# A change to a kernel

A Trainium2 kernel in raw Bass. Each change is traced through the code before it is run; then its result is given, and at the end why.

## The inputs

From the reference program:

~~~python
D_MODEL = 2048
BATCH = 1
SEQ = 256
DEPTH = 1
DEC_BATCH = 8
DEC_SEQ = 4
PAST_LEN = 2048
PAGE_SIZE = 128
N_BRANCH = 3
BRANCH_W = 3 * D_MODEL // 8
DK_A = 128
DV_A = 128
H_A = BRANCH_W // DV_A
CONV_W = 4
CHUNK_A = 64
DK_B = 64
DV_B = 128
H_B = BRANCH_W // DV_B
GLA_RANK = 16
GLA_NORMALIZER = 16.0
CHUNK_B = 16
N_C = 64
H_C = BRANCH_W // N_C
DECAY_LORA = 64
AAA_LORA = 64
GATE_LORA = 128
GN_EPS = 64e-5
D_FF = 5504
NORM_EPS = 1e-6
QKV_A = 2 * H_A * DK_A + H_A * DV_A
A_COLS = (QKV_A, H_A * DV_A, H_A, H_A)
B_COLS = (H_B * DK_B, H_B * DK_B, H_B * DV_B, H_B * DV_B, GLA_RANK)
C_COLS = (BRANCH_W, BRANCH_W, BRANCH_W, DECAY_LORA, AAA_LORA, GATE_LORA)
N_A = sum(A_COLS)
N_B = sum(B_COLS)
N_CC = sum(C_COLS)
N_GATE = N_BRANCH * D_MODEL
IN_COLS = (N_A, N_B, N_CC, N_GATE)
N_IN = sum(IN_COLS)
kernel_name = 'hybrid_gdn_gla_rwkv7_macaron_step'
~~~

The reference program's inputs, by name, type and shape:

~~~text
x_prompt: float32 [1, 256, 2048]
x_sample: float32 [8, 4, 2048]
state_gdn: float32 [1, 8, 6, 128, 128]
state_gdn_conv: float32 [1, 8, 3, 2304]
state_gla: float32 [1, 8, 6, 64, 128]
state_rwkv: float32 [1, 8, 12, 64, 64]
state_rwkv_shift: float32 [1, 8, 1, 2560]
w_in: float32 [1, 2048, 14108]
conv_a: float32 [1, 4, 2304]
a_log: float32 [1, 6]
dt_bias: float32 [1, 6]
gdn_norm: float32 [1, 128]
gla_gk_up: float32 [1, 16, 384]
gla_gk_bias: float32 [1, 384]
gla_norm: float32 [1, 128]
rwkv_mu: float32 [1, 2560]
rwkv_w0: float32 [1, 768]
rwkv_w_up: float32 [1, 64, 768]
rwkv_a0: float32 [1, 768]
rwkv_a_up: float32 [1, 64, 768]
rwkv_g_up: float32 [1, 128, 768]
rwkv_k_k: float32 [1, 768]
rwkv_k_a: float32 [1, 768]
rwkv_r_k: float32 [1, 768]
rwkv_ln_w: float32 [1, 768]
rwkv_ln_b: float32 [1, 768]
w_branch: float32 [1, 3, 768, 2048]
w_out: float32 [1, 2048, 2048]
norm_ff1: float32 [1, 2048]
w_ff1_up: float32 [1, 2048, 11008]
w_ff1_down: float32 [1, 5504, 2048]
norm_mix: float32 [1, 2048]
norm_ff2: float32 [1, 2048]
w_ff2_up: float32 [1, 2048, 11008]
w_ff2_down: float32 [1, 5504, 2048]
norm_final: float32 [2048]
~~~

## The kernel

This version passes the check below. Parts that the changes do not touch are left out, as marked.

~~~python
import math
from contextlib import ExitStack
import concourse.bass as bass
from concourse import mybir
F32 = mybir.dt.float32
F32R = mybir.dt.float32r
ALU = mybir.AluOpType
ACT = mybir.ActivationFunctionType
ADD, SUB, MUL = ALU.add, ALU.subtract, ALU.mult
P = 128
D = 2048
KD = D // P
TP, NSEQ, TS = 256, 8, 4
NT = TP + NSEQ * TS
FF = 5504
FT = FF // P
HALVES = (22, 21)
BW = 768
BT = BW // P
# ... lines 20 to 25 left out
CP, CL, CS = 32, 64, TS
BLOCKS = ((0, 128, CP), (128, 128, CP), (256, 32, CS))
GAP = 3
SEQW = TP + GAP
PW = SEQW + NSEQ * (TS + GAP)
CW = (TP // CP) * (CP + 1) + NSEQ * (CS + 1)
CWL = (TP // CL) * (CL + 1) + NSEQ * (CS + 1)
RING = 4
SLOT = 1024
AHEAD = 2
R_FF1, R_MIX, R_FF2, R_FIN, R_MU, R_W0, R_A0, R_KK, R_KA, R_RK, R_LNW, R_LNB, R_GDN, R_GLA = (
    0, 16, 32, 48, 64, 84, 90, 96, 102, 108, 114, 120, 126, 127)
R_BIAS = 72
def plan():
    ph = []
    def add(name, per_body, times, groups):
        ph.append(dict(name=name, n=per_body, times=times, groups=groups))
    def ff(f):
        for h, tiles in enumerate(HALVES):
# ... lines 45 to 49 left out
    add("low", 4, 1, 1)
    add("inC", 8, 5, 2)
    add("inA", 8, 6, 2)
# ... lines 53 to 59 stand in the diff
    for p in ph:
        p["base"] = list(use)
        p["per"] = [len(range(q, p["n"], RING)) for q in range(RING)]
        p["group0"] = group
        use = [u + p["times"] * c for u, c in zip(use, p["per"])]
        group += p["times"] * p["groups"]
# ... lines 66 to 77 stand in the diff
        base = (nc.sbuf_base + 63) // 64 * 64
        class Map:
            def __init__(self, at, end):
                self.at, self.end = (at + 31) // 32 * 32, end
            def __call__(self, name, shape, dt=F32):
                t = nc.alloc_sbuf_tensor_at(name, shape, dt, offset=self.at)
                n = 4
                for s in shape[1:]:
                    n *= s
                self.at += (n + 31) // 32 * 32
                assert self.at <= self.end, (name, self.at, self.end)
                return t
        fixed = Map(base, nc.sbuf_usable_end)
        x = fixed("x", [P, KD, NT])
        xh = fixed("xh", [P, KD, NT], F32R)
        xl = fixed("xl", [P, KD, NT], F32R)
# ... lines 94 to 115 left out
        arena0 = fixed.at
        y_at = nc.sbuf_usable_end // 64 * 64 - 3 * BT * NT * 4
# ... lines 118 to 120 left out
        stage = Map(arena0, nc.sbuf_usable_end)
        xrow = stage("xrow", [P, 3, D])
        prow = stage("prow", [P, 2, P])
# ... lines 124 to 133 stand in the diff
        work = tmp("work", [P, 2, NT])
        prodt = tmp("prodt", [P, 2, NT])
# ... lines 136 to 147 stand in the diff
            if name not in sems:
                sems[name] = ctx.enter_context(nc.semaphore(name))
            return sems[name]
        landed = [sem(f"landed{q}") for q in range(RING)]
        hi_ready = [sem(f"hi_ready{q}") for q in range(RING)]
        lo_ready = [sem(f"lo_ready{q}") for q in range(RING)]
        multiplied = [sem(f"multiplied{q}") for q in range(RING)]
        acc_empty = sem("acc_empty")
        gate_ready = sem("gate_ready")
# ... lines 157 to 161 left out
        w_branch = i["w_branch"][0].rearrange("b (k p) n -> p b k n", p=P)
# ... lines 163 to 165 left out
        def source(name, s, it):
# ... lines 167 to 176 left out
            if name.startswith("in"):
                g = 8 if name.endswith("t") else 2 * it + s // 4
                c0 = {"A": 0, "B": COL_B, "C": COL_C}[name[2]]
                return w_in[:, k:k + 4, bass.ds(g * 256 + c0, 256)], 4
            if name == "out":
# ... lines 182 to 189 stand in the diff
        def ahead(p, s, it):
            s += AHEAD
            if s < p["n"]:
                return s % RING, use(p, s, it)
# ... lines 194 to 213 left out
        def woven_units(engine, units):
            at = woven.get(engine, 0)
# ... lines 216 to 218 left out
        def next_slots(engine, upto):
            at = slots_split.get(engine, 0)
# ... lines 221 to 224 left out
        def sp_program(sp):
            for b, (t0, n, _) in enumerate(BLOCKS):
                src = i["x_prompt"][0][t0:t0 + n] if b < 2 else i["x_sample"].rearrange("b t d -> (b t) d")
                sp.dma_start(xrow[0:n, b, :], src).then_inc(sem("x_landed"), 16)
            for name in ORDER:
                p = PLAN[name]
                def body(it):
                    for s in range(p["n"]):
                        q = s % RING
                        src, kk = source(name, s, it)
                        if kk > 1 and len(src.shape) == 4:
                            dst = raw[:, q, :].rearrange("p (k c n) -> p k c n", k=kk, c=2)
# ... lines 237 to 242 left out
                        else:
                            dst = raw[:, q, 0:kk * 256].rearrange("p (k n) -> p k n", k=kk)
                            parts = [(dst[:, a:b, :], src[:, a:b, :]) for a, b in ((kk // 2, kk), (0, kk // 2))]
# ... lines 246 to 258 stand in the diff
                for b, (t0, n, _) in enumerate(BLOCKS):
                    dst = o["y_prompt"][0][t0:t0 + n] if b < 2 else o["y_sample"].rearrange("b t d -> (b t) d")
                    sp.wait_ge(sem("rows_out"), 3 * kq + b + 1)
                    sp.dma_start(dst[:, cols], xrow[0:n, b, cols]).then_inc(sem("stored"), 16)
            sp.wait_ge(sem("stored"), 12 * 16)
# ... lines 264 to 268 left out
        def pe_program(pe):
            def three(out, q, col, rh, rl, start, stop):
                w, wl = hi[:, q, col:col + P], lo[:, q, col:col + P]
                pe.matmul(out, w, rh, start=start, stop=False)
                pe.matmul(out, w, rl, start=False, stop=False)
                return pe.matmul(out, wl, rh, start=False, stop=stop)
            def phase(name):
                p = PLAN[name]
                down, br = name.startswith("down"), name == "branch"
                if not (down or name.startswith("up") and name != "up00" and name != "up10"):
                    pe.wait_ge(acc_empty, p["group0"])
                def body(it):
                    for s in range(p["n"]):
                        q = s % RING
                        pe.wait_ge(lo_ready[q], use(p, s, it) + 2)
                        if down:
                            f, h = int(name[4]), int(name[5])
                            pe.wait_ge(hid_lo, f * FT + h * HALVES[0] + s + 1)
                            for pos, pair in enumerate(down_pairs(h)):
                                if s == 0:
                                    pe.wait_ge(acc_empty, it * 4 + (p["group0"] + pos - 3))
# ... lines 290 to 296 left out
                        size = 2 if br else 4
                        g, r = s // size, s % size
                        G = it * p["groups"] + (p["group0"] + g)
                        if r == 0:
                            pe.wait_ge(acc_empty, G - 1)
                        if s < 4 and name in NORMED:
                            pe.wait_ge(sem("xn_ready"), KD * NORMED.index(name) + 4 * (s + 1))
# ... lines 304 to 316 stand in the diff
                                for c in range(2):
                                    mm = three(ps[:, g % 2 * 2 + c, 0:NT], q,
                                               (2 * k + c) * P, xh[:, 4 * r + k, :], xl[:, 4 * r + k, :],
                                               r == 0 and k == 0, r == 3 and k == 3)
                        mm.then_inc(multiplied[q], 1)
                        if late(name, it, s):
                            pe_norm(pe, NORMED.index(name))
                turns(pe, p, body)
# ... lines 325 to 332 stand in the diff
                        if n:
                            pe.wait_ge(sem("first_kept"), n)
                        else:
                            pe.wait_ge(acc_empty, G)
                    if k == 2 and r == 0:
# ... lines 338 to 347 stand in the diff
            pe_setup(pe)
# ... lines 349 to 370 left out
        def pe_setup(pe):
            for q in range(RING):
                pe.nop().then_inc(multiplied[q], 1)
# ... lines 374 to 388 left out
        def pe_norm(pe, n):
            for k in range(KD):
                pe.wait_ge(sem("sq_ready"), n * KD + k + 1)
                pe.matmul(ps[:, 7, 0:NT], ones[:, :], sq[:, k % 2, :], start=k == 0,
                          stop=k == KD - 1).then_inc(sem("sq_used"), 1)
        def act_program(act):
            def split(place):
# ... lines 396 to 398 left out
                act.activation(hi[:, q, :], raw[:, q, :], ACT.Copy).then_inc(hi_ready[q], 1)
            def phase(name):
                p = PLAN[name]
                size = {"up": 4, "do": p["n"], "br": 2}.get(name[0:2], 4)
                def body(it):
                    for s in range(p["n"]):
# ... lines 405 to 410 stand in the diff
                        G = it * p["groups"] + (p["group0"] + g)
                        if name.startswith("up"):
                            if late(name, it, s):
                                act_root(act, NORMED.index(name))
                            f, h = int(name[2]), int(name[3])
                            F = f * FT + h * HALVES[0] + (HALVES[h] - 1 if name.endswith("t") else it * 2 + g)
                            act.wait_ge(sem("gate_scaled"), F + 1)
                            act.activation(work[:, 1, :], work[:, 0, :], ACT.Silu).then_inc(gate_ready, 1)
                            act.wait_ge(sem("prod_ready"), F + 1)
# ... lines 420 to 432 stand in the diff
                for j, k in woven_units("act", units):
                    name, it, s = WOVEN_SLOTS[j]
# ... lines 435 to 443 stand in the diff
                    if c == 0:
                        act.wait_ge(sem("first_full"), n + 1)
                        if n:
                            act.wait_ge(sem("kept_stored"), 16 * n)
                        else:
                            act.wait_ge(sem("consts"), 2)
                    else:
                        act.wait_ge(multiplied[q], use(p, s, it) + 2)
                    done = acc_empty if c else sem("first_kept")
                    if name == "inA":
                        act.activation(kept[:, c, GAP:SEQW], ps[:, 6 + c, 0:TP], ACT.Copy)
                        act.activation(kept[:, c, SEQW:PW].rearrange("p (b t) -> p b t", t=GAP + TS)[:, :, GAP:],
                                       ps[:, 6 + c, TP:NT].rearrange("p (b t) -> p b t", t=TS),
                                       ACT.Copy).then_inc(done, 1)
                    else:
                        act.activation(kept[:, c, 0:NT], ps[:, 6 + c, 0:NT], ACT.Copy).then_inc(done, 1)
                    if c == 0:
                        continue
                    act.wait_ge(sem("first_kept"), n + 1)
                    if name == "inA":
# ... lines 464 to 471 stand in the diff
            def weave_split(upto):
                for j in next_slots("act", upto):
                    name, it, s = WOVEN_SLOTS[j]
                    split(ahead(PLAN[name], s, it))
# ... lines 476 to 495 left out
        def act_split(act, src, dst, n, done):
            for k in range(n):
                act.activation(dst[:, k, :], src[:, k, :], ACT.Copy).then_inc(done, 1)
        def act_setup(act):
            pass
        def act_norm(act, n):
            groups = (2, PLAN["low"]["group0"], PLAN["up10"]["group0"],
                      PLAN[LAST]["group0"] + 8)[n]
            act.wait_ge(acc_empty, groups)
            if n == 0:
                act.wait_ge(sem("x_copied"), 12)
            def high(k):
                act.wait_ge(sem("normed_ready"), n * KD + k + 1)
                act.activation(xh[:, k, :], normed[:, k % 2, :], ACT.Copy).then_inc(sem("xn_hi"), 1)
# ... lines 510 to 521 left out
        def act_square(act, n, k):
            if n or k > 1:
                act.wait_ge(sem("sq_used"), n * KD + k - 1)
# ... lines 525 to 531 left out
        def dve_program(dve):
            def split(place):
                q, u = place
                dve.wait_ge(hi_ready[q], u + 1)
                dve.tensor_tensor(lo[:, q, :], raw[:, q, :], hi[:, q, :].bitcast(F32),
                                  SUB).then_inc(lo_ready[q], 1)
            def phase(name):
                p = PLAN[name]
                size = {"up": 4, "do": p["n"], "br": 2}.get(name[0:2], 4)
                def body(it):
                    for s in range(p["n"]):
# ... lines 543 to 548 stand in the diff
                        G = it * p["groups"] + (p["group0"] + g)
                        if name.startswith("up"):
# ... lines 551 to 558 left out
                            dve.tensor_tensor(prodt[:, 0, :], ps[:, g % 2 * 2 + 1, 0:NT], rstd[:, :],
                                              MUL).then_inc(acc_empty, 1)
                            dve.wait_ge(acc_empty, G + 1)
                            dve.wait_ge(gate_ready, F + (KD // 2 * f + 1))
# ... lines 563 to 565 left out
                            dve.tensor_tensor(hidl[:, bass.ds(m, 1), :], prodt[:, 1:2, :],
                                              hidh[:, bass.ds(m, 1), :].bitcast(F32),
                                              SUB).then_inc(hid_lo, 1)
                        elif name.startswith("down"):
                            for pos, j in enumerate(down_pairs(int(name[5]))):
# ... lines 571 to 575 left out
                                dve.scalar_tensor_tensor(xx, ps[:, 2 * j:2 * j + 2, 0:NT], 0.5, xx,
                                                         MUL, ADD).then_inc(acc_empty, 1)
                        elif name == "out":
                            dve.wait_ge(multiplied[q], use(p, s, it) + 2)
                            xx = x[:, bass.ds((it * 2 + g) * 2, 2), :]
                            dve.tensor_tensor(xx, ps[:, g % 2 * 2:g % 2 * 2 + 2, 0:NT], xx,
                                              ADD).then_inc(acc_empty, 1)
                        elif name == "low":
                            dve.wait_ge(multiplied[q], use(p, s, it) + 2)
                            dve.tensor_copy(low[:, :, :], ps[:, 0:2, 0:NT]).then_inc(acc_empty, 1)
                        elif name.startswith("in"):
# ... lines 587 to 590 left out
                            for c in range(2):
                                cp = dve.tensor_copy(
                                    proj[:, bass.ds(m + c, 1), SEQW:PW].rearrange(
                                        "p o (b t) -> p (o b) t", t=GAP + TS)[:, :, GAP:],
# ... lines 595 to 621 stand in the diff
                    if k == 3:
                        weave_split(j + 1)
# ... lines 624 to 653 left out
        def dve_setup(dve):
            for q in range(RING):
                dve.nop().then_inc(lo_ready[q], 1)
            dve.wait_ge(sem("par_turned"), 1)
            dve.tensor_copy(par1[:, :], ps[:, 0, 0:P]).then_inc(acc_empty, 1)
            dve.tensor_copy(par2[:, 0:75], ps[:, 1, 0:75]).then_inc(acc_empty, 1)
# ... lines 660 to 666 left out
        def dve_norm(dve, n):
            if n in (1, 3):
                dve_root(dve, n)
            elif n:
                dve.wait_ge(acc_empty, PLAN["up10"]["group0"])
            else:
                dve.wait_ge(sem("x_copied"), 12)
            gain = (R_FF1, R_MIX, R_FF2, R_FIN)[n]
            for k in range(KD):
# ... lines 676 to 680 left out
                if k > 1:
                    dve.wait_ge(sem("xn_ready"), n * KD + k - 1)
# ... lines 683 to 692 left out
        def dve_root(dve, n):
            dve.wait_ge(sem("sq_used"), KD * (n + 1))
# ... lines 695 to 714 left out
            def need(self, step, by=1):
                self.needed[step] = self.needed.get(step, 0) + by
                self.eng.wait_ge(sem(step), self.needed[step])
# ... lines 718 to 724 left out
        proj = Map(arena0, y_c)("proj", [P, 24, PW])
        NEG = -math.exp(-0.5)
        def kind(b, long=CL):
# ... lines 728 to 791 left out
        def region(r, n, m, rows=None):
            rows = slice(0, n) if rows is None else rows
# ... lines 794 to 866 left out
        def dve_solve(dve, t, n, weave):
# ... lines 868 to 906 left out
            e.link(dve.tensor_tensor(T("tt"), region(2, n, n), T("tt"), ADD))
            e.mark(dve.tensor_copy(T("m16"), region(0, n, n)), "solve_kept")
            weave(next(units))
# ... lines 910 to 919 stand in the diff
            pool.dma_start(wloraC[0:64, :], i["rwkv_w_up"][0]).then_inc(sem("lora_landed"), 16)
# ... lines 921 to 926 left out
            pool.nop().then_inc(sem("shift_stored"), 1)
            stored = 2
            ts = tC[1]
            for g in range(2):
# ... lines 931 to 935 left out
                pool.wait_ge(sem("out_stored"), 16 * stored)
                pool.nop().then_inc(sem("C_states_stored"), 1)
# ... lines 938 to 943 left out
            for p in range(BT):
# ... lines 945 to 952 left out
                pool.wait_ge(sem("out_stored"), 16 * stored)
                pool.nop().then_inc(sem("C_so8_stored"), 1)
            e.need("C_recurred")
            pool.dma_start(gupC[:, :], i["rwkv_g_up"][0]).then_inc(sem("gup_landed"), 16)
            stored = pool_A(pool, e, stored)
            stored = pool_B(pool, e, stored)
        def pe_mixC(pe, weave):
            e = on(pe, "pe_chain")
            pe.wait_ge(acc_empty, PLAN["inA"]["group0"])
# ... lines 962 to 1128 left out
        def cums(cs, p0, b, tiles=3, long=CL):
# ... lines 1130 to 1273 left out
                        e.link(dve.tensor_tensor(A("rr"), r_, A("rr"), MUL))
# ... lines 1275 to 1294 left out
                        e.link(dve.tensor_tensor(t["qk"][0:n, 3 * par:3 * par + 3, :], parity(0, par, n, n), mb("ui"), MUL))
# ... lines 1296 to 1350 left out
                            e.mark(dve.tensor_tensor(t["vm"][:, :, :], bc(t["vT"][0:32, p, :], 1, NSEQ), sm, MUL), "ss_v_kept")
# ... lines 1352 to 1402 left out
            dve.nop().then_inc(sem("mixer_done"), 1)
# ... lines 1404 to 1442 left out
            pool.wait_ge(sem("mixer_done"), 1)
            pool.dma_start(rowsA[0:24, :], i["state_gdn_conv"][0].rearrange("b j n -> (b j) n")).then_inc(sem("a_landed"), 16)
            pool.wait_ge(sem("kept_stored"), 16 * GROUPS_A)
# ... lines 1446 to 1464 left out
        def sample_states(pool, e, stored, t, count, tag, src, dst, held=2):
            def load(h):
                pool.dma_start(t["s0", h % held][:, :, :], src(h)).then_inc(sem(f"{tag}_s0_{h % held}"), 16)
            load(0)
            load(1)
            if held > 2:
                pool.wait_ge(sem("A_decays_spent"), 1)
                load(2)
            for h in range(count):
                e.need("s_new")
                pool.dma_start(dst(h), t["s0", h % held][:, :, :]).then_inc(sem("out_stored"), 16)
                stored += 1
                pool.wait_ge(sem("out_stored"), 16 * stored)
                if h + held < count:
                    load(h + held)
            pool.nop().then_inc(sem("s_stored"), 1)
            return stored
        def pe_mixA(pe, weave):
# ... lines 1483 to 1503 left out
            for b in range(3):
                m, n, c, nch, t0, _ = kind(b)
                t = tA[b // 2]
                cols = slice(t0, t0 + n)
# ... lines 1508 to 1638 left out
        def dve_mixA(dve, weave):
# ... lines 1640 to 1682 left out
            for b in range(3):
# ... lines 1684 to 1704 left out
                e.link(dve.tensor_copy(R("gc"), ps[0:n, 1, 0:6]))
# ... lines 1706 to 1728 left out
                else:
                    e.mark(dve.tensor_tensor(pairs3(t["wr"][:, :, :], 1), chunks(q_, TS), chunks(t["eg"][:, :, :], TS), MUL), "mats")
                    dve.nop().then_inc(sem("A_decays_spent"), 1)
# ... lines 1732 to 1754 left out
                else:
# ... lines 1756 to 1765 left out
                    for h in range(6):
# ... lines 1767 to 1778 left out
                        weave(U["asso"])
            weave(U["afin"])
            dve.wait_ge(sem("s_stored"), 1)
            dve.nop().then_inc(sem("gate_free"), 1)
# ... lines 1783 to 1812 stand in the diff
            if n == P:
                t["s"] = m("sB", [P, 3, P])
                t["sw"] = m("swB", [P, 3, P])
# ... lines 1816 to 1826 stand in the diff
            for k in range(3):
                pool.dma_start(proj[:, 6 * k:6 * k + 6, 0:NT], projB[:, 6 * k:6 * k + 6, :]).then_inc(sem("projB_landed"), 16)
# ... lines 1829 to 1837 left out
            for par in range(2):
                pool.dma_start(o["gla_p"][0, 0].rearrange("(p r) k v -> r k p v", r=2)[par],
                               tB[0]["s"][64 * par:64 * par + 64, :, :]).then_inc(sem("out_stored"), 16)
            stored += 2
# ... lines 1842 to 1849 stand in the diff
            pe.wait_ge(sem("mixer_done"), 2)
            for p in range(3):
# ... lines 1852 to 1912 left out
            weave(U["bfin"])
            pe_head_norm(e, pe, "B", sqB)
            weave(U["bfin"])
# ... lines 1916 to 1924 stand in the diff
                t = tB[b // 2]
# ... lines 1926 to 1937 left out
                if n == P:
                    for j in range(nch):
                        e.need("sc_os")
                        for par in range(2):
                            ins = act.activation(ybuf[:, YB + par:YB + 6:2, t0 + CP * j:t0 + CP * j + CP],
                                                 ps[:, par, 0:3 * CP].rearrange("p (h t) -> p h t", t=CP), ACT.Copy)
                        e.mark(ins, "sc_o_kept")
                        weave(U["bsco"])
                else:
# ... lines 1947 to 1969 stand in the diff
            e.link(dve.memset(padB[:, :], 0.0))
            e.need("b_consts", 3)
# ... lines 1972 to 1979 left out
            for b in range(3):
                m, n, c, nch, t0, _ = kind(b, CP)
                t = tB[b // 2]
                if b == 2:
                    dve.nop().then_inc(sem("state_whole"), 1)
# ... lines 1985 to 1988 left out
                C = lambda k: chunks(t[k][:, :, :], c)
# ... lines 1990 to 1995 stand in the diff
                if n == P:
                    e.link(dve.scalar_tensor_tensor(A("rr"), q_, 64 ** -0.5, A("rr"), MUL, MUL))
# ... lines 1998 to 2008 left out
                    ins = dve.tensor_tensor(t["qk"][0:n, 3 * par:3 * par + 3, :], parity(0, par, n, n),
                                            bc((upper32 if n == P else m["ui"])[:, :], 1, 3), MUL)
# ... lines 2011 to 2023 left out
                else:
                    for p in range(3):
                        for par in range(2):
                            ins = dve.tensor_tensor(t["vm"][:, par, :, :], bc(t["vT"][0:32, 2 * p + par, :], 1, NSEQ), bc(seqmask[:, :], 2, P), MUL)
# ... lines 2028 to 2039 left out
                        for par in range(2):
                            yy = ybuf[:, YB + 2 * p + par, t0:t0 + n]
                            ins = dve.tensor_tensor(yy, ps[:, 2 + par, 0:32], yy, ADD)
                            if par:
                                e.mark(ins, "ss_s_kept")
# ... lines 2045 to 2061 stand in the diff
                   ("rwkv_a0", R_A0, 6), ("rwkv_k_k", R_KK, 6), ("rwkv_k_a", R_KA, 6),
                   ("rwkv_r_k", R_RK, 6), ("rwkv_ln_w", R_LNW, 6), ("rwkv_ln_b", R_LNB, 6),
                   ("gdn_norm", R_GDN, 1), ("gla_norm", R_GLA, 1)]
        PROWS = len(vectors) + 2
        def pool_program(pool):
# ... lines 2067 to 2086 left out
            pool.nop().then_inc(sem("consts"), 1)
# ... lines 2088 to 2111 left out
            pool.nop().then_inc(sem("consts"), 1)
# ... lines 2113 to 2155 left out
~~~

## The check

Each version is built for the chip and then run in the instruction-level simulator with its race detector on. The run must end, and the outputs must be finite and agree with the reference within bounds. A version can fail by a data race, a semaphore race, a deadlock, NaN or inf, wrong values, a read of memory that it has not written, or a refusal by the build. The simulator fills memory that was never written with NaN and refuses most reads of bytes that still belong to an earlier tile. The race detector takes semaphore waits and drains, with what follows from them, as order. Queue order serves between TensorE's matmuls and transposes, except in the row-tile case below; on another engine it does not order a compute instruction's write after an earlier compute instruction's read, whatever the distance. It also counts as data races, when nothing orders them, two engines on one PSUM bank and 32-partition quadrant, reads included; two matmuls from different row tiles of one tiling mode into one bank and quadrant; and two Pool instructions in which different Q7 cores both read or both write the same 16 partitions, the cores being counted from each operand's start partition. A wait on an engine's compute instruction covers its earlier compute instructions. Most reads of SBUF or PSUM bytes last written under another tensor's name are refused, padding included.

## Change 1, to the kernel above

~~~diff
--- before.py
+++ after.py
@@ -53,7 +53,9 @@
     add("inB", 8, 4, 2)
     add("inBt", 4, 1, 1)
     add("gate", 8, 12, 2)
-    add("branch", 12, 4, 6)
+    add("brC", 8, 2, 4)
+    add("brA", 8, 2, 4)
+    add("branch", 8, 2, 4)
     add("out", 8, 4, 2)
     ff(1)
     use, group = [0] * RING, 2
@@ -66,12 +68,15 @@
     return {p["name"]: p for p in ph}
 PLAN = plan()
 ORDER = list(PLAN)
-WOVEN = ("inA", "inB", "inBt", "gate")
+WOVEN = ("inA", "inB", "inBt", "gate", "brC", "brA")
 WOVEN_SLOTS = [(name, it, s) for name in WOVEN for it in range(PLAN[name]["times"])
                for s in range(PLAN[name]["n"])]
 GROUPS_A = PLAN["inB"]["group0"] - PLAN["inA"]["group0"]
 GROUPS_B = PLAN["gate"]["group0"] - PLAN["inB"]["group0"]
-GROUPS_G = PLAN["branch"]["group0"] - PLAN["gate"]["group0"]
+GROUPS_G = PLAN["brC"]["group0"] - PLAN["gate"]["group0"]
+GROUPS_R = PLAN["branch"]["group0"] - PLAN["brC"]["group0"]
+def slots_of(name):
+    return 2 if name.startswith("br") else 4
 def build(nc, i, o):
     ctx = ExitStack()
     with ctx:
@@ -124,10 +129,14 @@
         ymap = Map(y_at, nc.sbuf_usable_end)
         ybuf = ymap("ybuf", [P, 3 * BT, NT])
         YB, YA, YC = 0, BT, 2 * BT
-        BRANCHES, Y_OF = (0, 2, 1), (YA, YC, YB)
+        BRANCH_OF, Y_OF = {"brC": 2, "brA": 0, "branch": 1}, {"brC": YC, "brA": YA, "branch": YB}
+        Y_ORDER = [Y_OF[name] + k for name in ("brC", "brA", "branch") for k in range(BT)]
         ysp = Map(y_at - 2 * 3 * BT * NT * 4, y_at)
-        yh = ysp("yh", [P, 3 * BT, NT], F32R)
-        yl = ysp("yl", [P, 3 * BT, NT], F32R)
+        ysplit = ysp("ysplit", [P, 2 * 3 * BT, NT], F32R)
+        def y_high(y):
+            return ysplit[:, y if y < BT else y + BT, :]
+        def y_low(y):
+            return ysplit[:, y + BT if y < BT else y + 3 * BT, :]
         mmap = Map(y_at, nc.sbuf_usable_end)
         merged = mmap("merged", [P, KD, NT])
         tmp = Map(hid.at, y_at)
@@ -136,12 +145,14 @@
         sq = tmp("sq", [P, 2, NT])
         rstd = tmp("rstd", [P, NT])
         normed = tmp("normed", [P, 2, NT])
-        bmap = Map(arena0, ysp.at)
-        gates = bmap("gates", [P, 2, 3, 2 * NT])
+        gates = Map(arena0, arena0 + 12 * PW * 4)("gates", [P, 2, 3, 2 * NT])
+        bmap = Map(arena0 + 18 * PW * 4, y_at - 2 * 3 * BT * NT * 4)
+        raws = bmap("raws", [P, 2, 2, 2 * NT])
         gated = bmap("gatedY", [P, 2, NT])
         projA = nc.dram_tensor("projA", (P, 24, PW), F32, kind="Internal").ap()
         projB = nc.dram_tensor("projB", (P, 18, NT), F32, kind="Internal").ap()
         gatesD = nc.dram_tensor("gatesD", (P, 3, KD * NT), F32, kind="Internal").ap()
+        rawsD = nc.dram_tensor("rawsD", (P, 2, KD * NT), F32, kind="Internal").ap()
         ps = ctx.enter_context(nc.psum_tensor("ps", [P, 8, 512], F32))
         sems = {}
         def sem(name):
@@ -182,8 +193,8 @@
                 return w_out[:, k:k + 4, bass.ds((2 * it + s // 4) * 256, 256)], 4
             if name == "gate":
                 return w_in[:, k:k + 4, bass.ds((2 * it + s // 4) * 256 + COL_GATE, 256)], 4
-            pair, n, r = s // 6, BRANCHES[s // 2 % 3], s % 2
-            return w_branch[:, n, 3 * r:3 * r + 3, bass.ds((2 * it + pair) * 256, 256)], 3
+            n, r = BRANCH_OF[name], s % 2
+            return w_branch[:, n, 3 * r:3 * r + 3, bass.ds((4 * it + s // 2) * 256, 256)], 3
         def use(p, s, it):
             q = s % RING
             return it * p["per"][q] + (p["base"][q] + s // RING)
@@ -246,13 +257,6 @@
                         sp.wait_ge(lo_ready[q], use(p, s, it) + 1)
                         for dst, src in parts:
                             sp.dma_start(dst, src).then_inc(landed[q], 16)
-                        if name == "branch" and s % 6 == 3:
-                            pair = s // 6
-                            sp.wait_ge(sem("B_whole"), 1)
-                            sp.wait_ge(sem("kept_stored"), 16 * (GROUPS_A + GROUPS_B + GROUPS_G))
-                            sp.wait_ge(acc_empty, it * 6 + (p["group0"] + 3 * pair - 3))
-                            sp.dma_start(gates[:, pair, :, :],
-                                         gatesD[:, :, bass.ds(it * (4 * NT) + 2 * pair * NT, 2 * NT)]).then_inc(sem("gates_landed"), 16)
                 turns(sp, p, body)
             for kq in range(4):
                 cols = slice(kq * 512, (kq + 1) * 512)
@@ -304,13 +308,13 @@
                         if name == "out" and s < 4:
                             pe.wait_ge(sem("merged_ready"), 2 * s + 2)
                         if br:
-                            y0 = Y_OF[g % 3] + 3 * r
-                            if s < 6:
-                                pe.wait_ge(sem("y_ready"), 3 * (s + 1))
+                            y0 = YB + 3 * r
+                            if s < 2:
+                                pe.wait_ge(sem("y_ready"), 2 * BT + 3 * (s + 1))
                             for k in range(3):
                                 for c in range(2):
                                     mm = three(ps[:, g % 2 * 2 + c, 0:NT], q, (2 * k + c) * P,
-                                               yh[:, y0 + k, :], yl[:, y0 + k, :],
+                                               y_high(y0 + k), y_low(y0 + k),
                                                r == 0 and k == 0, r == 1 and k == 2)
                         else:
                             for k in range(4):
@@ -325,8 +329,9 @@
             def weave(units):
                 for j, k in woven_units("pe", units):
                     name, it, s = WOVEN_SLOTS[j]
-                    p, q, r = PLAN[name], s % RING, s % 4
-                    G = p["group0"] + it * p["groups"] + s // 4
+                    size = slots_of(name)
+                    p, q, r = PLAN[name], s % RING, s % size
+                    G = p["group0"] + it * p["groups"] + s // size
                     n = G - PLAN["inA"]["group0"]
                     c, half = divmod(k, 2)
                     if k == 0 and r == 0:
@@ -338,10 +343,18 @@
                         pe.wait_ge(acc_empty, G)
                     if k == 0:
                         pe.wait_ge(lo_ready[q], use(p, s, it) + 2)
-                    for kk in (2 * half, 2 * half + 1):
-                        mm = three(ps[:, 6 + c, 0:NT], q, (2 * kk + c) * P, xh[:, 4 * r + kk, :],
-                                   xl[:, 4 * r + kk, :], r == 0 and kk == 0, r == 3 and kk == 3)
-                    if k == 1 and r == 3:
+                    if size == 2:
+                        y0 = Y_OF[name] + 3 * r
+                        if it == 0 and s < 2 and k == 0:
+                            pe.wait_ge(sem("y_ready"), Y_ORDER.index(y0) + 3)
+                        for kk in (2,) if half else (0, 1):
+                            mm = three(ps[:, 6 + c, 0:NT], q, (2 * kk + c) * P, y_high(y0 + kk),
+                                       y_low(y0 + kk), r == 0 and kk == 0, r == 1 and kk == 2)
+                    else:
+                        for kk in (2 * half, 2 * half + 1):
+                            mm = three(ps[:, 6 + c, 0:NT], q, (2 * kk + c) * P, xh[:, 4 * r + kk, :],
+                                       xl[:, 4 * r + kk, :], r == 0 and kk == 0, r == 3 and kk == 3)
+                    if k == 1 and r == size - 1:
                         mm.then_inc(sem("first_full"), 1)
                     if k == 3:
                         mm.then_inc(multiplied[q], 1)
@@ -405,6 +418,10 @@
                         q = s % RING
                         if not (name == LAST and it == 1 and s + AHEAD >= p["n"]):
                             split(ahead(p, s, it))
+                        if name == "branch" and s % 2 == 0:
+                            act.wait_ge(sem(f"gates_landed{s // 2 % 2}"), it * 32 + 16 * (s // 4 + 1))
+                            gg = gates[:, s // 2 % 2, :, :]
+                            act.activation(gg, gg, ACT.Sigmoid).then_inc(gate_ready, 1)
                         if (s + 1) % size:
                             continue
                         g = s // size
@@ -420,13 +437,9 @@
                             m = HALVES[int(name[3])] - 1 if name.endswith("t") else it * 2 + g
                             act.activation(hidh[:, bass.ds(m, 1), :], prodt[:, 1:2, :],
                                            ACT.Copy).then_inc(hid_hi, 1)
-                        if name == "branch" and g % 3 == 0:
-                            act.wait_ge(sem("gates_landed"), it * 32 + 16 * (g // 3 + 1))
-                            gg = gates[:, g // 3, :, :]
-                            act.activation(gg, gg, ACT.Sigmoid).then_inc(gate_ready, 1)
-                        if name == "branch" and g % 3 == 2:
-                            act.wait_ge(sem("gated"), it * 4 + 2 * (g // 3 + 1))
-                            pair = bass.ds((it * 2 + g // 3) * 2, 2)
+                        if name == "branch":
+                            act.wait_ge(sem("gated"), it * 4 + (g + 1))
+                            pair = bass.ds((it * 4 + g) * 2, 2)
                             act.activation(xh[:, pair, :], merged[:, pair, :], ACT.Copy).then_inc(sem("merged_hi"), 1)
                 turns(act, p, body, name == LAST)
             def weave(units):
@@ -435,9 +448,10 @@
                     p, q = PLAN[name], s % RING
                     if k == 0:
                         weave_split(j + 1)
-                    if k % 2 == 0 or s % 4 < 3:
+                    size = slots_of(name)
+                    if k % 2 == 0 or s % size < size - 1:
                         continue
-                    g = it * p["groups"] + s // 4
+                    g = it * p["groups"] + s // size
                     G = p["group0"] + g
                     n = G - PLAN["inA"]["group0"]
                     c = k // 2
@@ -464,8 +478,12 @@
                         dst, src = projA[:, 2 * g:2 * g + 2, :], kept[:, :, :]
                     else:
                         m = n - GROUPS_A
-                        dst = (projB[:, 2 * m:2 * m + 2, :] if name != "gate" else
-                               gatesD[:, g // 8, g % 8 * 2 * NT:(g % 8 * 2 + 2) * NT].rearrange("p (c t) -> p c t", c=2))
+                        if name == "gate":
+                            dst = gatesD[:, g // 8, g % 8 * 2 * NT:(g % 8 * 2 + 2) * NT].rearrange("p (c t) -> p c t", c=2)
+                        elif size == 2:
+                            dst = rawsD[:, BRANCH_OF[name] // 2, g * 2 * NT:(g * 2 + 2) * NT].rearrange("p (c t) -> p c t", c=2)
+                        else:
+                            dst = projB[:, 2 * m:2 * m + 2, :]
                         src = kept[:, :, 0:NT]
                     act.wait_ge(acc_empty, G + 1)
                     act.dma_start(dst, src).then_inc(sem("kept_stored"), 16)
@@ -543,6 +561,15 @@
                         q = s % RING
                         if not (name == LAST and it == 1 and s + AHEAD >= p["n"]):
                             split(ahead(p, s, it))
+                        if name == "branch" and s % 2 == 0:
+                            g = s // 2
+                            dve.wait_ge(gate_ready, it * 4 + (FT + g + 1))
+                            dve.wait_ge(sem(f"raws_landed{g % 2}"), it * 32 + 16 * (g // 2 + 1))
+                            rr = raws[:, g % 2, :, :]
+                            dve.tensor_tensor(rr, rr, gates[:, g % 2, 0:3:2, :], MUL).then_inc(sem("raws_gated"), 1)
+                            dve.wait_ge(sem("raws_gated"), it * 4 + (g + 1))
+                            dve.tensor_tensor(merged[:, bass.ds((it * 4 + g) * 2, 2), :].rearrange("p c t -> p (c t)"),
+                                              rr[:, 0, :], rr[:, 1, :], ADD).then_inc(sem("raws_summed"), 1)
                         if (s + 1) % size:
                             continue
                         g = s // size
@@ -595,27 +622,20 @@
                                     ps[:, b + c, TP:NT].rearrange("p (b t) -> p b t", t=TS))
                             cp.then_inc(acc_empty, 1)
                         elif name == "branch":
-                            n, m = g % 3, (it * 2 + g // 3) * 2
                             dve.wait_ge(multiplied[q], use(p, s, it) + 2)
-                            if n == 0:
-                                dve.wait_ge(gate_ready, it * 2 + (FT + g // 3 + 1))
-                            br = ps[:, g % 2 * 2:g % 2 * 2 + 2, 0:NT]
-                            gg = gates[:, g // 3, BRANCHES[n], :].rearrange("p (c t) -> p c t", c=2)
-                            if n == 0:
-                                dve.tensor_tensor(merged[:, bass.ds(m, 2), :], gg, br,
-                                                  MUL).then_inc(acc_empty, 1)
-                            else:
-                                dve.tensor_tensor(gated[:, :, :], gg, br,
-                                                  MUL).then_inc(acc_empty, 1)
-                                dve.wait_ge(acc_empty, G + 1)
-                                mm = merged[:, bass.ds(m, 2), :]
-                                dve.tensor_tensor(mm, mm, gated[:, :, :], ADD).then_inc(sem("gated"), 1)
-                                dve.wait_ge(sem("gated"), it * 4 + (2 * (g // 3) + n))
-                            if n == 2:
-                                dve.wait_ge(sem("merged_hi"), it * 2 + (g // 3 + 1))
-                                pair = bass.ds(m, 2)
-                                dve.tensor_tensor(xl[:, pair, :], merged[:, pair, :], xh[:, pair, :].bitcast(F32),
-                                                  SUB).then_inc(sem("merged_ready"), 1)
+                            m = (it * 4 + g) * 2
+                            gg = gates[:, g % 2, BRANCH_OF[name], :].rearrange("p (c t) -> p c t", c=2)
+                            dve.tensor_tensor(gated[:, :, :], gg, ps[:, g % 2 * 2:g % 2 * 2 + 2, 0:NT],
+                                              MUL).then_inc(acc_empty, 1)
+                            dve.wait_ge(acc_empty, G + 1)
+                            dve.wait_ge(sem("raws_summed"), it * 4 + (g + 1))
+                            mm = merged[:, bass.ds(m, 2), :]
+                            dve.tensor_tensor(mm, mm, gated[:, :, :], ADD).then_inc(sem("gated"), 1)
+                            dve.wait_ge(sem("gated"), it * 4 + (g + 1))
+                            dve.wait_ge(sem("merged_hi"), it * 4 + (g + 1))
+                            pair = bass.ds(m, 2)
+                            dve.tensor_tensor(xl[:, pair, :], merged[:, pair, :], xh[:, pair, :].bitcast(F32),
+                                              SUB).then_inc(sem("merged_ready"), 1)
                 turns(dve, p, body, name == LAST)
             def weave(units):
                 for j, k in woven_units("dve", units):
@@ -910,10 +930,10 @@
             e.need("solve_out")
             e.mark(dve.tensor_tensor(T("tt"), region(2, n, n), T("tt"), ADD), "solve_kept")
             weave(next(units))
-        U = dict(feat=6, hist=16, shift=60, rec=6, bfeat=6, lora=6, lora2=3, kk=8, prod=9, tok=2,
+        U = dict(feat=6, hist=16, shift=40, rec=6, bfeat=9, lora=6, lora2=3, kk=8, prod=9, tok=2,
                  wz=2, z=1, scz=1, sco=2, s0t=2, ssz=1, szt=2, sso=3, s8t=2, fin=4,
-                 conv=4, head=8, hl=8, aba=4, gc=6, aprod=8, az=4, ascz=2, asco=6, assz=1, asso=2,
-                 bgk=20, fin2=15, hn=12, afin=8, afin2=15, bfin=10, bprod=3, bsco=1, bsso=4)
+                 conv=3, head=8, hl=8, aba=4, gc=6, aprod=8, az=4, ascz=2, asco=6, assz=1, asso=2,
+                 bgk=22, fin2=15, hn=12, afin=8, afin2=15, bfin=16, bprod=4, bsco=2, bsso=5)
         def pool_mixers(pool):
             e = on(pool, "pool_chain2")
             pool.wait_ge(acc_empty, PLAN["inC"]["group0"])
@@ -1783,30 +1803,35 @@
             dve_head_norm(e, dve, "A", sqG, zgG[:, :, :], YA, R_GDN)
             weave(U["afin2"])
             dve.nop().then_inc(sem("mixer_done"), 1)
-        def dve_head_norm(e, dve, tag, sq_, gate, y0, gain, meanwhile=None):
+        def dve_head_norm(e, dve, tag, sq_, gate, y0, gain):
             Y = ybuf[:, y0:y0 + 6, :]
             e.mark(dve.tensor_tensor(sq_[:, :, :], Y, Y, MUL), "hn_sq")
-            if meanwhile:
-                meanwhile(0, 2 * BT)
             e.need("fin_rs")
             e.link(dve.scalar_tensor_tensor(Y, Y, par1[:, gain:gain + 1], sq_[:, :, :], MUL, MUL))
             e.link(dve.tensor_tensor(Y, Y, gate, MUL))
         startB = arena0 + 18 * PW * 4
-        mapB = Map(startB, y_at)
+        ys_at = y_at - 2 * 2 * BT * NT * 4
+        mapB = Map(startB, ys_at)
         upper32 = mapB("upper32", [P, P])
         notlead = mapB("notlead", [P, CW])
+        csB_at = mapB.at
         csB = mapB("csB", [P, 3, CW])
+        sqB = Map(startB, ys_at)("sqB", [P, BT, NT])
         startB = mapB.at
-        preB = Map(startB, y_at)
+        preB = Map(startB, ys_at)
         gkupB = Map(y_at - 2048, y_at)("gkupB", [RANK, 384])
         gxB = preB("gxB", [P, 3, NT])
         glB = preB("glB", [P, 3, NT])
         padB = preB("padB", [P, CW])
         def maps_B(n, tag):
-            m = Map(startB, y_at)
-            t = {"qk": m("qk" + tag, [P, 6, n])}
+            m = Map(startB, ys_at)
+            t = {}
             for k in ("dm", "ri", "ki", "kl", "rr"):
                 t[k] = m(k + tag, [P, 3, n])
+            if n < P:
+                m = Map(csB_at, ys_at)
+                t["vm"] = m("vmB", [32, 2, NSEQ, P])
+            t["qk"] = m("qk" + tag, [P, 6, n])
             t["klT"] = m("klT" + tag, [P, 3, P])
             t["vT"] = m("vT" + tag, [P, 6, P])
             t["pl"] = m("pl" + tag, [P, 3, 8])
@@ -1816,11 +1841,9 @@
             else:
                 for k in range(2):
                     t["s0", k] = m(f"s0B{k}", [P, NSEQ, P])
-                t["vm"] = m("vmB", [32, 2, NSEQ, P])
                 t["rr2"] = m("rr2B", [P, 3, 2 * 32])
             return t
         tB = [maps_B(P, "Bp"), maps_B(32, "Bs")]
-        sqB = Map(startB, y_at)("sqB", [P, BT, NT])
         def pool_B(pool, e, stored):
             pool.wait_ge(sem("mixer_done"), 2)
             pool.wait_ge(sem("kept_stored"), 16 * (GROUPS_A + GROUPS_B))
@@ -1842,8 +1865,20 @@
             pool.wait_ge(sem("out_stored"), 16 * stored)
             pool.nop().then_inc(sem("state_stored"), 2)
             rows = lambda x, p: x[0].rearrange("b h k v -> (h k) b v")[p * P:(p + 1) * P]
-            return sample_states(pool, e, stored, tB[1], 3, "B",
-                                 lambda p: rows(i["state_gla"], p), lambda p: rows(o["gla_s"], p))
+            stored = sample_states(pool, e, stored, tB[1], 3, "B",
+                                   lambda p: rows(i["state_gla"], p), lambda p: rows(o["gla_s"], p))
+            pool.wait_ge(sem("gates_free"), 1)
+            pool.wait_ge(sem("kept_stored"), 16 * (GROUPS_A + GROUPS_B + GROUPS_G))
+            for pair in range(KD // 2):
+                if pair > 1:
+                    pool.wait_ge(sem("merged_ready"), pair - 1)
+                cols = slice(2 * pair * NT, 2 * (pair + 1) * NT)
+                pool.dma_start(gates[:, pair % 2, :, :], gatesD[:, :, cols]).then_inc(sem(f"gates_landed{pair % 2}"), 16)
+                if pair == 0:
+                    pool.wait_ge(sem("B_whole"), 1)
+                    pool.wait_ge(sem("kept_stored"), 16 * (GROUPS_A + GROUPS_B + GROUPS_G + GROUPS_R))
+                pool.dma_start(raws[:, pair % 2, :, :], rawsD[:, :, cols]).then_inc(sem(f"raws_landed{pair % 2}"), 16)
+            return stored
         def pe_mixB(pe, weave):
             e = on(pe, "pe_chain")
             pe.wait_ge(sem("gk_landed"), 16)
@@ -1916,9 +1951,12 @@
             e.need("sums_read", 6)
         def act_mixB(act, weave):
             e = on(act, "act_chain")
+            act.wait_ge(sem("mixer_done"), 2)
+            split_y(act, 0, BT)
             e.need("B_gx")
             e.link(act.activation(glB[:, :, :], glB[:, :, :], ACT.Exp, scale=-1.0))
             e.mark(act.activation(glB[:, :, :], glB[:, :, :], ACT.Ln, bias=ones[:, 0:1]), "B_gl")
+            split_y(act, BT, 2 * BT)
             weave(U["bgk"])
             for b in range(3):
                 m, n, c, nch, t0, _ = kind(b, CP)
@@ -1947,23 +1985,26 @@
                     for p in range(3):
                         weave(U["bsso"])
             weave(U["bfin"])
-            e.need("gate_free")
             e.link(act.activation(proj[:, 12:18, 0:NT], proj[:, 12:18, 0:NT], ACT.Silu))
-            split_y(act, Y_ORDER[0:2 * BT])
             act_root_of(e, act, sqB, 1.0 / P, 0, 1)
             weave(U["bfin"])
             act.wait_ge(sem("B_whole"), 1)
-            split_y(act, Y_ORDER[2 * BT:])
-        Y_ORDER = [y + k for y in Y_OF for k in range(BT)]
-        def split_y(act, tiles):
-            for k in tiles:
-                act.activation(yh[:, k, :], ybuf[:, k, :], ACT.Copy).then_inc(sem("y_hi"), 1)
+            split_y(act, 2 * BT, 3 * BT)
+        def split_y(act, k0, k1):
+            for y in Y_ORDER[k0:k1]:
+                act.activation(y_high(y), ybuf[:, y, :], ACT.Copy).then_inc(sem("y_hi"), 1)
+        def rest_y(dve, k0, k1):
+            for k in range(k0, k1):
+                y = Y_ORDER[k]
+                dve.wait_ge(sem("y_hi"), k + 1)
+                dve.tensor_tensor(y_low(y), ybuf[:, y, :], y_high(y).bitcast(F32), SUB).then_inc(sem("y_ready"), 1)
         def dve_mixB(dve, weave):
             e = on(dve, "dve_chain")
             e.need("B_gk")
             for p in range(3):
                 e.link(dve.tensor_scalar(gxB[:, p, :], ps[:, p, 0:NT], par2[:, R_BIAS + p:R_BIAS + p + 1], None, ADD))
             e.mark(dve.scalar_tensor_tensor(glB[:, :, :], gxB[:, :, :], -1.0, gxB[:, :, :], MUL, ALU.max), "B_gx")
+            rest_y(dve, 0, BT)
             weave(U["bgk"])
             e.need("B_gl")
             e.link(dve.scalar_tensor_tensor(gxB[:, :, :], gxB[:, :, :], 0.0, glB[:, :, :], ALU.min, SUB))
@@ -1990,6 +2031,8 @@
                 A = lambda k: t[k][:, :, :]
                 e.link(dve.tensor_tensor(C("dm"), inc, mid, SUB))
                 e.mark(dve.tensor_tensor(C("kl"), end, inc, SUB), "diff")
+                if b == 0:
+                    rest_y(dve, BT, 2 * BT)
                 e.need("B_exps")
                 q_, k_ = proj[:, 0:3, t0:t0 + n], proj[:, 3:6, t0:t0 + n]
                 e.link(dve.scalar_tensor_tensor(A("ri"), q_, 64 ** -0.5, A("ri"), MUL, MUL))
@@ -2045,17 +2088,12 @@
                             else:
                                 e.link(ins)
             weave(U["bfin"])
+            dve.nop().then_inc(sem("gates_free"), 1)
+            dve_head_norm(e, dve, "B", sqB, proj[:, 12:18, 0:NT], YB, R_GLA)
+            weave(U["bfin"])
             dve.wait_ge(sem("s_stored"), 2)
-            dve.nop().then_inc(sem("gate_free"), 1)
-            def rest(k0, k1):
-                for k in range(k0, k1):
-                    y = Y_ORDER[k]
-                    dve.wait_ge(sem("y_hi"), k + 1)
-                    dve.tensor_tensor(yl[:, y, :], ybuf[:, y, :], yh[:, y, :].bitcast(F32), SUB).then_inc(sem("y_ready"), 1)
-            dve_head_norm(e, dve, "B", sqB, proj[:, 12:18, 0:NT], YB, R_GLA, rest)
-            weave(U["bfin"])
             dve.nop().then_inc(sem("B_whole"), 1)
-            rest(2 * BT, 3 * BT)
+            rest_y(dve, 2 * BT, 3 * BT)
             dve.wait_ge(sem("y_ready"), 3 * BT)
         vectors = [("norm_ff1", R_FF1, 16), ("norm_mix", R_MIX, 16), ("norm_ff2", R_FF2, 16),
                    ("norm_final", R_FIN, 16), ("rwkv_mu", R_MU, 20), ("rwkv_w0", R_W0, 6),
~~~

### Trace

1. Hunks in order.
 - `plan`: "branch" 12×4 becomes brC, brA, branch, each 8 slots × 2 turns, 4 groups.
 - WOVEN gains brC and brA; GROUPS_G is re-based, GROUPS_R and `slots_of` are new.
 - `yh`/`yl` become one `ysplit` with `y_high`/`y_low`.
 - `gates` stays at arena0; `raws`, `gated` sit at arena0+18·PW·4; `rawsD` is new.
 - `source` gets new columns; SP loses the gates load.
 - PE: branch and weave read `y_high`/`y_low`, weave into banks 6 and 7.
 - ACT: sigmoid per pair, merged_hi per pair, rawsD store.
 - DVE: raws product and sum, then the B product and add.
 - U counts change; the B maps end at `ys_at`; vmB and sqB move; `gate_free` in B goes; Pool loads gates and raws; y is split early.

2. Counts of groups. Old branch: 4·6 = 24 groups. New: 3·(2·4) = 24. Each phase has 8 slots, 2 per ring position, so `use` advances by 2 per turn. In weave, G = group0 + it·4 + s//2, and n runs on from gate: gate ends at local 23, brC starts at 24. Every woven group gives one `first_full`, one `first_kept`, one `acc_empty` and one `kept_stored` of 16. Consistent with GROUPS_R = 16.

3. Columns and branch numbers. brC reads w_branch 2, brA 0, branch 1, at (4·it+s//2)·256: 0, 256, ..., 1792 over 8 groups. `rawsD[:, BRANCH_OF//2]`: C to 1, A to 0. The product uses `gates[:, ., 0:3:2, :]`, rows 0 and 2, shape [P,2,576], against rr [P,2,576]. A pairs with gate 0 and C with gate 2. The old pairing (0,2,1) with (YA,YC,YB) agrees.

4. PE woven matmuls. For size 2, half 0 takes kk 0,1 and half 1 takes kk 2. Start is at r=0, kk=0, stop at r=1, kk=2. `first_full` comes at k=1, r=1, after kk=2 of c=0. y waits: brC s=0,1 give 3 and 6; brA give 9 and 12; branch gives 15 and 18. Those are exactly the positions in `Y_ORDER` (C, A, B).

5. Could PE wait for y before DVE can make it? `rest_y(dve, 0, BT)` stands before `weave(U["bgk"])`, and `rest_y(dve, BT, 2*BT)` in block 0 before "B_exps". ACT splits the same tiles without waiting on them. A deadlock needs brC (unit 720 on) to fall inside mixer A, or brA (unit 784) before block 0. Visible B counts: bgk 22, bsco 2·8 = 16, bsso 5·3 = 15, bfin at least 32, plus bfeat 9 and bprod 4 repeated; two woven phases need 128 units. The order of magnitude fits brC inside B. The remaining weave calls are left out, so the exact position cannot be added up.

6. ysplit layout, tile 1152 bytes. B high 0..5, B low 6..11; A and C high 12..23, low 24..35. So the A/C part is 24·1152 = 27648 bytes, which is y_at − ys_at. B temporaries stop at ys_at and can meet only B's split, written after `B_whole`, which follows `s_stored` 2.

7. gkupB lies at y_at−2048 to −512, inside tiles 34 and 35 (low C). ACT's early `split_y(0, BT)` writes tiles 18..23 only. DVE writes low C after `e.need("B_gk")`, hence after PE's reads. The early ACT writes follow `mixer_done` 2, which DVE gives after `s_stored` and its head norm. No overlap in time.

8. Sample map, offsets from startB (original). upper32 512, notlead 1216 (CW = 304), so csB is at 1728, then 5376. dm..rr of Bs: 5376 to 7296. vmB: 1728 to 9920, over csB and dm..rr. Is anything there still read when vm is written? cs is consumed by "diff" and the exps; ri and ki by the products behind qk; kl goes to klT, rr to rr2. The copies to klT and rr2 are in left-out lines, so that order is not visible. The exempt tensors (qk, klT, vT, pl, s0, rr2) come after 9920, an arrangement that fits those consumers.

9. s0B0 and s0B1: 15392 to 23584, rr2 to 24352. The old end was 29920, so the map shrank. sqB covers 0 to 6912, clear of s0, so moving `s_stored` behind the head norm leaves no store reading sqB's bytes. PE's vm reads feed the s0 updates that DVE has already awaited. The total against ys_at depends on arena0, whose terms are left out.

10. Removed `e.need("gate_free")` before Silu on proj 12:18. Its partner nop went too, and A's pair stays at 1. Silu works in place on 12:18; DVE reads it after `fin_rs`, which ACT gives later. The wait for the third `projB_landed` load is in left-out lines; the one semaphore with three loads makes 48 the useful count.

11. gates over proj: 12·288·4 = 13824 ≤ 12·315·4 = 15120, so proj 12:18 is untouched. Pool waits `gates_free`, given after all q, k, v work. raws (9216) and gated (2304) end at 11520 over sqB and vm; the load waits `B_whole`, after the head norm's links.

12. Ring of gates and raws. Pair = 4·it+g, slot g%2. Pair 2 waits `merged_ready` 1, so DVE finished pair 0, which includes the sigmoid. Landed waits: it·32+16·(g//2+1): pairs 0,1 → 16; 2,3 → 32; 7 → 64. One load in flight per semaphore.

13. Branch semaphores. `gate_ready` adds 8, matching KD//2·f for the second FF. `raws_gated`, `raws_summed`, `gated`, `merged_hi`: it·4+g+1 each. DVE waits its own sums before reading merged, and `gated` before reuse. merged overlays ybuf, and DVE ends mixer B with `y_ready` 18, which covers ACT's reads through `y_hi`. "out" waits 2s+2 of 8 pairs.

14. Progress: ACT sigmoid for pair g+1 needs a load that needs `merged_ready` g, given at group g−1. Splits two slots ahead are issued before that stall, so no cycle.

15. Forecast: no visible line fails. Riskiest is vmB over kl and rr, with the woven unit position next; for the new gates ring `pool.wait_ge(sem("merged_ready"), pair - 1)` is the closing line. A pass is expected, with doubt from hidden lines.

Verdict before the run: it passes the check (chance of passing: 75 in 100).

### Result

The version passed the check.

## Why change 1 passed

A near version failed with a semaphore race:

~~~text
SemaphoreRace: Pool (I-3127) increments semaphore 159:gates_landed from 16 to 32 and is not ordered after Activation (I-5503)'s wait for it >= 16, which can be met by Pool (I-3123) (incremented it to 16) and also by this update: on hardware the wait may pass after either.
~~~

From that version to this one:

~~~diff
--- before.py
+++ after.py
@@ -420,5 +420,5 @@
                             split(ahead(p, s, it))
                         if name == "branch" and s % 2 == 0:
-                            act.wait_ge(sem("gates_landed"), it * 64 + 16 * (s // 2 + 1))
+                            act.wait_ge(sem(f"gates_landed{s // 2 % 2}"), it * 32 + 16 * (s // 4 + 1))
                             gg = gates[:, s // 2 % 2, :, :]
                             act.activation(gg, gg, ACT.Sigmoid).then_inc(gate_ready, 1)
@@ -565,5 +565,5 @@
                             g = s // 2
                             dve.wait_ge(gate_ready, it * 4 + (FT + g + 1))
-                            dve.wait_ge(sem("raws_landed"), it * 64 + 16 * (g + 1))
+                            dve.wait_ge(sem(f"raws_landed{g % 2}"), it * 32 + 16 * (g // 2 + 1))
                             rr = raws[:, g % 2, :, :]
                             dve.tensor_tensor(rr, rr, gates[:, g % 2, 0:3:2, :], MUL).then_inc(sem("raws_gated"), 1)
@@ -1874,9 +1874,9 @@
                     pool.wait_ge(sem("merged_ready"), pair - 1)
                 cols = slice(2 * pair * NT, 2 * (pair + 1) * NT)
-                pool.dma_start(gates[:, pair % 2, :, :], gatesD[:, :, cols]).then_inc(sem("gates_landed"), 16)
+                pool.dma_start(gates[:, pair % 2, :, :], gatesD[:, :, cols]).then_inc(sem(f"gates_landed{pair % 2}"), 16)
                 if pair == 0:
                     pool.wait_ge(sem("B_whole"), 1)
                     pool.wait_ge(sem("kept_stored"), 16 * (GROUPS_A + GROUPS_B + GROUPS_G + GROUPS_R))
-                pool.dma_start(raws[:, pair % 2, :, :], rawsD[:, :, cols]).then_inc(sem("raws_landed"), 16)
+                pool.dma_start(raws[:, pair % 2, :, :], rawsD[:, :, cols]).then_inc(sem(f"raws_landed{pair % 2}"), 16)
             return stored
         def pe_mixB(pe, weave):
~~~

The easiest place to break was the Pool ring that loads `gates` and `raws`. Pool waits on `merged_ready` only `if pair > 1`, so no wait on these loads' landing or on their consumers stands between the loads of pairs 0 and 1, and both may be in flight.

In the near version both raised `gates_landed`. ACT's first wait was for 16, and nothing ordered pair 1's increment, "from 16 to 32", after it or after pair 0's increment. The message names that increment and that wait. Its rule is that a wait must not be one that a later update, ordered neither after the wait nor after the increments the wait counts, can also meet. The Trainium skill's DMA page gives the chip's reason: sixteen engines finish independently, so two DMAs sharing a semaphore can fill each other's count, and each in-flight slot needs its own.

This version uses `sem(f"gates_landed{pair % 2}")`. The next load on that semaphore, pair + 2, follows `pool.wait_ge(sem("merged_ready"), pair - 1)`. For pair 2 that is 1. DVE gives it after waiting `gate_ready`, which ACT raises after its own landed wait for pair 0. So the increment is ordered after the wait.

`raws_landed` had the same shape and got the same split. The message does not name it, so a race there is likely, not shown.

The trace in hindsight. The forecast was right. Step 12 decided it: slot `g%2`, pair 2 behind `merged_ready` 1, landed waits of 16, 32 and up to 64, and "One load in flight per semaphore". It did not spell out that pairs 0 and 1 overlap and would race on a shared semaphore.

The byte sums recount: vmB 1728 to 9920, sample map end 24352 against 29920, gates 13824 within 15120.

Steps 5, 8, 9 and 10 leaned on left-out lines: woven unit positions, the copies to klT and rr2, PE's vm reads and the arena total, and the `projB_landed` wait. The pass settles these for the simulator, not the chip.

To carry over. When a change adds a ring of DMA loads, count how many may be in flight before the first back-pressure wait, give each slot its own semaphore, and check that the slot's next load is issued only after a signal that follows the consumer's wait on the previous one and its reads of the slot or, as far as the semaphore alone goes, that wait or the previous one's landing.
